# A change to a kernel

A Trainium2 kernel in raw Bass. Each change is traced through the code before it is run; then its result is given, and at the end why.

## The inputs

From the reference program:

~~~python
D_MODEL = 1024
BATCH = 1
SEQ = 256
DEPTH = 2
CHUNK = 64
WINDOW = 128
WINDOW_CHUNKS = WINDOW // CHUNK
EPS = 1e-6
NEG_INF = -1e30
N_Q_HEADS = 8
N_KV_HEADS = 2
HEAD_DIM = 64
ATTN_WIDTH = N_Q_HEADS * HEAD_DIM
KV_WIDTH = N_KV_HEADS * HEAD_DIM
GLA_HEADS = 4
GLA_WIDTH = D_MODEL - ATTN_WIDTH
GLA_HEAD_V = GLA_WIDTH // GLA_HEADS
GLA_KEY_WIDTH = GLA_WIDTH // 2
GLA_HEAD_K = GLA_KEY_WIDTH // GLA_HEADS
GATE_RANK = 16
GATE_TAU = 16.0
D_FF = 2816
IN_COLS = ATTN_WIDTH + 2 * KV_WIDTH + 2 * GLA_KEY_WIDTH + GLA_WIDTH + GATE_RANK + GLA_WIDTH
kernel_name = "hymba_swa_sink_gla_macaron"
_drawn_inputs = setup_inputs
def setup_inputs(seed: int = 0) -> dict:
    key = jax.random.key(seed)
    ks = jax.random.split(key, 24)
    nrm = lambda k, shape, scale: jax.random.normal(k, shape, jnp.float32) * scale
    gain = lambda k, shape: 1.0 + 0.02 * jax.random.normal(k, shape, jnp.float32)
    L, D, F = DEPTH, D_MODEL, D_FF
    return {
        "x": jax.random.normal(ks[0], (BATCH, SEQ, D), jnp.float32),
        "ffn1_norm": gain(ks[1], (L, D)),
        "ffn1_w_gate": nrm(ks[2], (L, D, F), D ** -0.5),
        "ffn1_w_up": nrm(ks[3], (L, D, F), D ** -0.5),
        "ffn1_w_down": nrm(ks[4], (L, F, D), F ** -0.5),
        "mix_norm": gain(ks[5], (L, D)),
        "w_in": nrm(ks[6], (L, D, IN_COLS), D ** -0.5),
        "attn_sinks": nrm(ks[7], (L, N_Q_HEADS), 0.5),
        "attn_out_norm": gain(ks[8], (L, ATTN_WIDTH)),
        "gla_gate_up": nrm(ks[9], (L, GATE_RANK, GLA_KEY_WIDTH), GATE_RANK ** -0.5),
        "gla_gate_bias": nrm(ks[10], (L, GLA_KEY_WIDTH), 0.1),
        "gla_out_norm": gain(ks[11], (L, GLA_HEAD_V)),
        "w_out": nrm(ks[12], (L, D, D), D ** -0.5),
        "ffn2_norm": gain(ks[13], (L, D)),
        "ffn2_w_gate": nrm(ks[14], (L, D, F), D ** -0.5),
        "ffn2_w_up": nrm(ks[15], (L, D, F), D ** -0.5),
        "ffn2_w_down": nrm(ks[16], (L, F, D), F ** -0.5),
        "final_norm": gain(ks[17], (D,)),
    }
def setup_inputs(seed=0):
    import zlib
    import numpy as np
    out = dict(_drawn_inputs(seed))
    spreads = {}
    factors = {'ffn1_norm': 3.634,
     'attn_out_norm': 13.384,
     'gla_gate_bias': 2.728,
     'gla_out_norm': 20.429,
     'ffn2_norm': 6.114,
     'final_norm': 8.248,
     'attn_sinks': 4.845}
    for name, (base, spread) in spreads.items():
        noise = np.random.default_rng([zlib.crc32(name.encode()), seed]).standard_normal(out[name].shape)
        drawn = base * np.exp(spread * noise) if base else spread * noise
        out[name] = __import__('jax').numpy.asarray(drawn.astype(out[name].dtype))
    for name, factor in factors.items():
        out[name] = (out[name] * factor).astype(out[name].dtype)
    return out
~~~

## The kernel

This version passes the check below. Parts that the changes do not touch are left out, as marked.

~~~python
from contextlib import ExitStack
import concourse.bass as bass
from concourse import mybir
F32 = mybir.dt.float32
F32R = mybir.dt.float32r
I32 = mybir.dt.int32
ALU = mybir.AluOpType
ACT = mybir.ActivationFunctionType
AX = mybir.AxisListType
P = 128
SEQ = 256
D = 1024
DEPTH = 2
KT = D // P
TT = SEQ // P
FF = 2816
UC = 256
GROUPS = FF // UC
FT = UC // P
CHUNK = 64
NCH = SEQ // CHUNK
HEADS = 8
HD = 64
GH = 4
DK = 64
RANK = 16
TAU = 16.0
EPS = 1e-6
SLOT = KT * UC
WIDE = UC + RANK
C_Q, C_K = 0, 512
C_QG, C_KG, C_VG, C_RG = 768, 1024, 1280, 1808
G_MIX, G_FFN2, G_NEXT = 0, KT, 2 * KT
G_ATT = 3 * KT
G_BIAS = G_ATT + 4
G_GLA = G_BIAS + 2
G_SINK = G_GLA + 1
G_UP = G_SINK + HEADS
NPAR = G_UP + 256
SEEN = 320
K_DIST, K_MASK, K_ID = 0, SEEN, SEEN + P
NCST = K_ID + P
FU = 3 * GROUPS
MU = 15
LU = 2 * FU + MU
FFN_TURN = (0, (FU + MU) // 3)
MIX_TURN = FU // 3
TURNS = LU // 3
FIRST = [(0,), (1,), (2, 3), (4, 5), (6, 7)]
LAST = len(FIRST) - 1
QUEUED = 2
WO_K = [(0,), (1,), (2, 3), (4,), (5,), (6, 7)]
WIDTH = [SLOT, KT * WIDE] + [SLOT] * 7 + [D * len(ks) for ks in WO_K]
(M_KV, M_V1, M_Q0, M_Q1, M_QG, M_KG, M_V0, M_R0, M_R1, M_WO) = range(10)
PAIRED = [M_Q0, M_Q1, M_WO, M_WO + 1, M_WO + 2]
BLOCKS = ((1, 64, 192), (0, 256, 128))
ST = 1
WARM = 11
SETS = 4
KEEP = 10
ENDS = [(0, 2), (2, 4), (4, 5), (5, 6), (6, 8)]
RS = 8
MAGIC = float(0x5F3759DF)
def head(s):
    return s // 2 + 4 * (s % 2)
def trunk(nc, xt, par_d, gain0_d, cst_d, fg, fu, fd, w_in, w_out, out):
    ctx = ExitStack()
    with ctx:
        def sb(name, shape, dt=F32):
            return ctx.enter_context(nc.sbuf_tensor(name, shape, dt))
        def sem(name):
            return ctx.enter_context(nc.semaphore(name))
        raw = sb("raw", [P, 3, KT * WIDE])
        whi = sb("whi", [P, 3, KT * WIDE], F32R)
        wlo = sb("wlo", [P, 3, KT * WIDE], F32R)
        resid = sb("resid", [P, KT, SEQ])
        rs_v = sb("rs_v", [P, 8])
# ... lines 78 to 83 left out
        sqsum_a = sb("sqsum_a", [P, SEQ])
        par = sb("par", [P, NPAR])
        gain0 = sb("gain0", [P, KT])
        cst = sb("cst", [P, NCST])
        ones = sb("ones", [P, P])
        unread = sb("unread", [P, 2])
        keep = sb("keep", [P, SEQ])
        rs_a = sb("rs_a", [P, 8])
        rs_y = sb("rs_y", [P, 8])
        rcol = sb("rcol", [P, TT])
        rB = sb("rB", [P, SEQ])
        work = sb("work", [P, 4 * FT, SEQ])
        a32, s32, u32, h32 = (work[:, FT * i:FT * (i + 1), :] for i in range(4))
        mx = sb("mx", [P, HEADS, 2])
        sb("gap_h", [P, 32])
        h_parts = sb("h_parts", [P, 4, FT, SEQ], F32R)
        hhi = [h_parts[:, i] for i in range(2)]
        hlo = [h_parts[:, 2 + i] for i in range(2)]
        kv = sb("kv", [P, 2, SEQ])
        qT = sb("qT", [P, 4, SEQ])
        lr_tok = sb("lr_tok", [P, TT, RANK])
        glr = sb("glr", [RANK, SEQ])
        va = sb("va", [P, TT, P])
        z = sb("z", [P, 2, SEQ])
        az = sb("az", [P, 2, SEQ])
        la = sb("la", [P, 2, SEQ])
        bb = sb("bb", [P, 2, SEQ])
        bd = sb("bd", [P, 2, SEQ])
        eb = sb("eb", [P, 2, SEQ])
        enb = sb("enb", [P, 2, SEQ])
        qe = sb("qe", [P, 2, SEQ])
        kg = sb("kg", [P, 2, SEQ])
        ke = sb("ke", [P, 2, SEQ])
        kend = sb("kend", [P, 2, SEQ])
        ket = sb("ket", [P, 4, P])
        S = sb("S", [P, HEADS, 3 * P])
        PT = sb("PT", [P, HEADS, 3 * P])
# ... lines 121 to 123 left out
        L = sb("L", [P, HEADS, 2])
# ... lines 125 to 127 left out
        AT = sb("AT", [P, 8, P])
# ... lines 129 to 134 left out
        def o_tile(tt, h):
            return ps[1 + h % 2][:, tt * UC + h // 2 * P:tt * UC + (h // 2 + 1) * P]
# ... lines 137 to 139 left out
        ps = [ctx.enter_context(nc.psum_tensor(f"ps{i}", [P, 512], F32)) for i in range(8)]
        acc = [ps[4 + i][:, :].rearrange("p (m t) -> p m t", m=2) for i in range(4)]
        def tiles(bank):
            return ps[bank][:, :].rearrange("p (m t) -> p m t", m=2)
        def split_views(slot, width, halves):
            r, h, lo = raw[:, slot, 0:width], whi[:, slot, 0:width], wlo[:, slot, 0:width]
            if halves:
                r = r.rearrange("p (h n c) -> p h n c", h=2, c=HD)
                h, lo = (w.rearrange("p (n h c) -> p h n c", h=2, c=HD) for w in (h, lo))
            return r, h, lo
        ident = cst[:, K_ID:K_ID + P]
# ... lines 151 to 163 left out
        s_gain0 = sem("gain0_loaded")
        s_par = sem("par_loaded")
        s_cst = sem("cst_loaded")
        s_set = sem("buffers_set")
        s_keep = sem("keep_set")
        table_in = sem("table_in")
        hi_done = sem("hi_done")
        lo_done = sem("lo_done")
        unit_done = sem("unit_done")
        acc_pair = sem("acc_pair")
        resid_up = sem("resid_up")
        xhi_done = sem("xhi_done")
        xlo_done = sem("xlo_done")
        sq_done = sem("sq_done")
        sum_step = sem("sum_step")
        pool_sum = sem("pool_sum")
        r_copied = sem("r_copied")
        sqsum_done = sem("sqsum_done")
        ss_done = sem("ss_done")
        rs_step = sem("rs_step")
        eps_in = sem("eps_in")
        rb_ps = sem("rb_ps")
        rb_done = sem("rb_done")
        a_done, silu_done, u_done, h_done, hhi_done, hlo_done = (
            sem(n) for n in ("a_done", "silu_done", "u_done", "h_done", "hhi_done", "hlo_done"))
        kv_ev, lr_tok_ev, lr_ps, lr_ev, q_ev = (sem(n) for n in ("kv_ev", "lr_tok_ev", "lr_ps", "lr_ev", "q_ev"))
        vt_ps, va_ev, logit_ps = sem("vt_ps"), sem("va_ev"), sem("logit_ps")
        z_ev, gate_act, lg_done, la_done, b_done, bd_done = (
            sem(n) for n in ("z_ev", "gate_act", "lg_done", "la_done", "b_done", "bd_done"))
        eb_done, enb_done, eend_done = sem("eb_done"), sem("enb_done"), sem("eend_done")
        qg_ev, qe_done, kg_ev, ke_done, kend_done = (
            sem(n) for n in ("qg_ev", "qe_done", "kg_ev", "ke_done", "kend_done"))
        sc_ps, S_ev, max_done, soft_step, nm_done, ds_done = (
            sem(n) for n in ("sc_ps", "S_ev", "max_done", "soft_step", "nm_done", "ds_done"))
        exp_done, es_done, inv_step, pn_done = (
            sem(n) for n in ("exp_done", "es_done", "inv_step", "pn_done"))
        ket_ps, ket_ev, pt_ps, pt_ev, pv_ps, at_ev = (
            sem(n) for n in ("ket_ps", "ket_ev", "pt_ps", "pt_ev", "pv_ps", "at_ev"))
        v_ev, A_ps, A_ev, upd_ps, st_done = (sem(n) for n in ("v_ev", "A_ps", "A_ev", "upd_ps", "st_done"))
        sg_done, o_ps, og_done, og_ps = (sem(n) for n in ("sg_done", "o_ps", "og_done", "og_ps"))
        asq_done, asum_done, ass_done, rA_ps = (
# ... lines 205 to 211 left out
        def first_piece(q, u, ks, signal):
            w, c = ((fg[0], 0), (fu[0], 0), (fg[0], UC), (fu[0], UC))[u]
            q.dma_start(raw[:, u % 3, ks[0] * UC:(ks[-1] + 1) * UC].rearrange("p (k c) -> p k c", k=len(ks)),
                        w[0, ks[0] * P:(ks[-1] + 1) * P, c:c + UC].rearrange("(k p) c -> p k c", p=P)
                        ).then_inc(signal, 16)
        @block.sync
        def _(sp):
            def load(slot, turn, src, width, shape):
                sp.wait_ge(lo_done, 3 * turn + slot - 2)
                sp.sem_inc(waits_met, 1)
                dst = raw[:, slot, 0:width]
                if shape:
                    dst = dst.rearrange(*shape[0], **shape[1])
                sp.dma_start(dst, src).then_inc(loaded[slot], 16)
            by_k = (("p (k c) -> p k c",), dict(k=KT))
            by_f = (("p (k c) -> p k c",), dict(k=FT))
            def up_unit(w, l, g):
                return w[bass.ds(l, 1), :, bass.ds(g * UC, UC)].rearrange("a (k p) c -> p (a k) c", p=P)
            def down_unit(w, l, g):
                return w[bass.ds(l, 1), bass.ds(g * UC, UC), :].rearrange("a (k p) c -> p (a k) c", p=P)
            def group0(f, l, turn):
                load(0, turn, up_unit(fg[f], l, 0), SLOT, by_k)
                load(1, turn, up_unit(fu[f], l, 0), SLOT, by_k)
            def group(f, l, g, turn):
                load(2, turn + g - 1, up_unit(fg[f], l, g), SLOT, by_k)
                load(0, turn + g, up_unit(fu[f], l, g), SLOT, by_k)
                load(1, turn + g, down_unit(fd[f], l, g - 1), SLOT, by_f)
# ... lines 239 to 252 left out
            for l in range(DEPTH):
# ... lines 254 to 258 left out
                sp.sem_inc(waits_met, 1)
                sp.dma_start(par[:, :], par_d[bass.ds(l, 1), :, :].rearrange("a p n -> p (a n)")).then_inc(s_par, 16)
                with sp.Fori(2, GROUPS) as g:
                    group(0, l, g, t0)
# ... lines 263 to 306 left out
        def _(pe):
            def three(o, w_hi, w_lo, x_hi, x_lo, start, stop):
                pe.matmul(o, w_hi, x_hi, start=start, stop=False, skip_group_check=True)
                pe.matmul(o, w_hi, x_lo, start=False, stop=False, skip_group_check=True)
                return pe.matmul(o, w_lo, x_hi, start=False, stop=stop, skip_group_check=True)
            def split_ready(slot, turn):
                pe.wait_ge(lo_done, 3 * turn + slot + 1)
            def weights(slot, k, per, a, n):
                return (whi[:, slot, k * per + a:k * per + a + n], wlo[:, slot, k * per + a:k * per + a + n])
            def sum_of(m, alone):
                return tiles(2)[:, 0, :] if alone and m == KT - 1 else acc[m // 2][:, m % 2, :]
            def up_tile(o, slot, ft):
                for k in range(KT):
                    w_hi, w_lo = weights(slot, k, UC, ft * P, P)
                    last = three(o, w_hi, w_lo, xhi[:, k, :], xlo[:, k, :], k == 0, k == KT - 1)
                return last
            def up(slot, turn, bank):
                split_ready(slot, turn)
                for ft in range(FT):
                    last = up_tile(tiles(bank)[:, ft, :], slot, ft)
                last.then_inc(unit_done, 1)
# ... lines 328 to 340 left out
            def finish(slot, turn, per_k, x_hi, x_lo):
                split_ready(slot, turn)
                for m in range(KT):
                    for n, (h, lo) in enumerate(zip(x_hi, x_lo)):
                        w_hi, w_lo = weights(slot, n, per_k, m * P, P)
                        last = three(sum_of(m, False), w_hi, w_lo, h, lo, False, n == len(x_hi) - 1)
                    if m == KT - 1:
                        last.then_inc(unit_done, 1)
                    elif m % 2:
                        last.then_inc(acc_pair, 1)
            def finish_two(turn, grp):
                def add(m, slot, ft, stop=False):
                    w_hi, w_lo = weights(slot, ft, D, m * P, P)
                    return three(sum_of(m, True), w_hi, w_lo, hhi[slot - 1][:, ft, :], hlo[slot - 1][:, ft, :], False, stop)
# ... lines 355 to 369 left out
            def square_sums(v):
                pe.wait_ge(sqsum_done, v + 1)
                for t in range(TT):
                    last = pe.matmul(ps[3][:, t:t + 1], sqsum[:, t * P:(t + 1) * P], ones[:, 0:1],
                                     start=True, stop=True, skip_group_check=True)
                last.then_inc(ss_done, 1)
            def spread(o, call, y, n):
                pe.wait_ge(rs_step, RS * (call + 1))
                for i in range(n):
                    last = pe.transpose(o[i // 4][:, i % 4 * P:(i % 4 + 1) * P], y[:, i:i + 1].to_broadcast([P, P]), ident)
                return last
            def half_rows(bank):
                for _ in range(2):
                    pe.matmul(ps[bank][:, 0:P], ident[0:HD, :], ident[0:HD, :],
                              start=True, stop=True, skip_group_check=True)
            def spread_r(call, y):
                spread([ps[3][:, 256:512]], call, y, TT).then_inc(rb_ps, 1)
            def up_pairs(bank, slot, v):
                for p in range(KT // 2):
                    for ft in range(FT):
                        for k in (2 * p, 2 * p + 1):
                            if ft == 0:
                                pe.wait_ge(xlo_done, KT * v + k + 1)
                            w_hi, w_lo = weights(slot, k, UC, ft * P, P)
                            last = three(tiles(bank)[:, ft, :], w_hi, w_lo, xhi[:, k, :], xlo[:, k, :],
                                         k == 0 and ft == 0, k == KT - 1)
                last.then_inc(unit_done, 1)
            def piece_hi(u, p, bank):
                if p < LAST:
                    pe.wait_ge(hi_piece, 3 * p + u + 1)
                else:
                    pe.wait_ge(hi_done, u + 1)
                for k in FIRST[p]:
                    for ft in range(FT):
                        pe.matmul(tiles(bank)[:, ft, :], weights(u, k, UC, ft * P, P)[0], xhi[:, k, :],
                                  start=k == 0 and ft == 0, stop=False, skip_group_check=True)
# ... lines 406 to 451 left out
            def begin_ffn(v, t):
                split_ready(0, t)
                up_pairs(2, 0, v)
                split_ready(1, t)
                pe.wait_ge(resid_up, 4 * (v + 1))
                up_tile(tiles(7)[:, 0, :], 1, 0)
                square_sums(v)
                up_tile(tiles(7)[:, 1, :], 1, 1).then_inc(unit_done, 1)
# ... lines 460 to 497 left out
            def project(i, t, o, between=None):
                slot, turn = i % 3, t + i // 3
                split_ready(slot, turn)
                for ft in range(FT):
                    last = up_tile(o[:, ft, :], slot, ft)
                    if ft == 0 and between:
                        between()
                last.then_inc(unit_done, 1)
            def project_tokens(i, t, outs, between=None):
                slot, turn = i % 3, t + i // 3
                split_ready(slot, turn)
                per = WIDTH[i] // KT
                for tt in range(TT):
                    for k in range(KT):
                        w_hi, w_lo = weights(slot, k, per, 0, per)
                        x = slice(tt * P, (tt + 1) * P)
                        last = three(outs[tt], xhi[:, k, x], xlo[:, k, x], w_hi, w_lo, k == 0, k == KT - 1)
                    if tt == 0 and between:
                        between()
                last.then_inc(unit_done, 1)
            def scores(s, l):
                j, b, bank = s // 2, HD * (s % 2), 5 + s % 3
                if s >= 3:
                    pe.wait_ge(S_ev, HEADS * l + s - 2)
                for t, a, n in BLOCKS:
                    last_key = (t + 1) * P
                    last = pe.matmul(ps[bank][:, a:a + n], qT[b:b + HD, j, t * P:(t + 1) * P],
                                     kv[b:b + HD, 0, last_key - n:last_key],
                                     start=True, stop=True, skip_group_check=True)
                last.then_inc(sc_ps, 1)
            def turn_probs(s, l):
                bank = 5 + s % 3
                pe.wait_ge(pn_done, HEADS * l + s + 1)
                if s < 3:
                    pe.wait_ge(S_ev, HEADS * (l + 1))
                else:
                    pe.wait_ge(pt_ev, HEADS * l + s - 2)
                for b in range(3):
                    last = pe.transpose(ps[bank][:, b * P:(b + 1) * P], S[:, s, b * P:(b + 1) * P], ident)
                last.then_inc(pt_ps, 1)
            def mix(l):
                t = l * TURNS + MIX_TURN
                v = 3 * l + 1
                ev = l + 1
                split_ready(0, t)
                up_pairs(0, 0, v)
                project_tokens(M_V1, t, [ps[1][:, 0:WIDE], ps[2][:, 0:WIDE]], lambda: square_sums(v))
                pe.wait_ge(resid_up, 4 * (v + 1))
                spread_r(5 * l + 1, rcol)
                def rank_tokens():
                    pe.wait_ge(rb_done, v + 1)
                    pe.wait_ge(lr_tok_ev, 2 * ev)
                    for tt in range(TT):
                        last = pe.transpose(ps[3][0:RANK, tt * P:(tt + 1) * P], lr_tok[:, tt, :], ident)
                    last.then_inc(lr_ps, 1)
                project(M_Q0, t, tiles(7), rank_tokens)
                pe.wait_ge(kv_ev, ev)
                pe.wait_ge(lr_ev, ev)
                for tt in range(TT):
                    last = pe.transpose(ps[3][:, tt * P:(tt + 1) * P], kv[:, 1, tt * P:(tt + 1) * P], ident)
                last.then_inc(vt_ps, 1)
                pe.wait_ge(s_par, 16 * (l + 1))
                for j in range(2):
                    last = pe.matmul(tiles(4)[:, j, :], par[0:RANK, G_UP + j * P:G_UP + (j + 1) * P], glr[:, :],
                                     start=True, stop=True, skip_group_check=True)
                last.then_inc(logit_ps, 1)
                project(M_Q1, t, tiles(0))
                pe.wait_ge(q_ev, 2 * l + 1)
                for s in range(3):
                    scores(s, l)
                pe.wait_ge(v_ev, 4 * l + 2)
                project(M_QG, t, tiles(1))
                pe.wait_ge(q_ev, 2 * l + 2)
                for s in range(3, 6):
                    scores(s, l)
                project(M_KG, t, tiles(2))
                for s in range(6, HEADS):
                    scores(s, l)
                project_tokens(M_V0, t, [ps[0][:, 0:UC], ps[0][:, UC:2 * UC]])
# ... lines 577 to 591 left out
                for j in range(2):
                    for tt in range(TT):
                        last = pe.transpose(ps[1][:, (2 * j + tt) * P:(2 * j + tt + 1) * P],
                                            kend[:, j, tt * P:(tt + 1) * P], ident)
                last.then_inc(ket_ps, 1)
                for s in range(HEADS):
# ... lines 598 to 627 left out
                def attention_sums():
                    pe.wait_ge(asum_done, ev)
                    for tt in range(TT):
                        last = pe.matmul(ps[3][:, tt:tt + 1], sqsum_a[:, tt * P:(tt + 1) * P], ones[:, 0:1],
                                         start=True, stop=True, skip_group_check=True)
                    last.then_inc(ass_done, 1)
# ... lines 634 to 677 left out
            pe.sem_inc(unit_done, ST)
            pe.wait_ge(s_set, 1)
            for _ in range(WARM):
                pe.matmul(ps[3][:, 0:P], ones[:, :], ones[:, :], start=True, stop=True, skip_group_check=True)
            pe.wait_ge(s_set, SETS)
            for l in range(DEPTH):
                ffn(0, l)
# ... lines 685 to 689 left out
            def column_sums(squares, first=False, last=False):
                for t in range(TT):
                    done = pe.matmul(ps[3][:, t:t + 1], squares[:, t * P:(t + 1) * P], ones[:, 0:1],
                                     start=first and t == 0, stop=last, skip_group_check=True)
                return done
            def tile_sums(m, **flags):
                pe.wait_ge(sq_done, 2 * (3 * DEPTH - 1) + m - 2)
                return column_sums(sq[:, m, :], **flags)
# ... lines 698 to 706 left out
        def _(act):
            def split_hi(slot, turn, width=SLOT, halves=False):
                act.wait_ge(loaded[slot], 16 * (turn if slot else turn - 1))
                act.wait_ge(unit_done, ST + 3 * turn + slot - 2)
                r, h, _ = split_views(slot, width, halves)
                nc.scalar.activation(h, r, ACT.Copy).then_inc(hi_done, 1)
            def first_hi(u, p):
                act.wait_ge(s_piece[u][p], 16)
                c = slice(FIRST[p][0] * UC, (FIRST[p][-1] + 1) * UC)
                nc.scalar.activation(whi[:, u, c], raw[:, u, c], ACT.Copy
                                     ).then_inc(hi_piece if p < LAST else hi_done, 1)
            def fourth_hi(p):
                act.wait_ge(s_fourth[p], 16)
                if p + 1 < LAST:
                    act.wait_ge(first_free, p + 2)
                else:
                    act.wait_ge(unit_done, ST + 1)
                c = slice(2 * p * UC, (2 * p + 2) * UC)
                nc.scalar.activation(whi[:, 0, c], raw[:, 0, c], ACT.Copy
                                     ).then_inc(hi_piece if p < KT // 2 - 1 else hi_done, 1)
            def half_hi(ft):
                act.wait_ge(loaded[1], 16)
                act.wait_ge(unit_done, ST + 2)
                c = slice(ft * D, (ft + 1) * D)
                nc.scalar.activation(whi[:, 1, c], raw[:, 1, c], ACT.Copy).then_inc(hi_done if ft else half_up, 1)
            def gains(v, gain):
                for p in range(KT // 2):
                    act.wait_ge(resid_up, 4 * v + p + 1)
                    for m in (2 * p, 2 * p + 1):
                        nc.scalar.activation(xhi[:, m, :], resid[:, m, :], ACT.Copy,
                                             scale=gain[:, m:m + 1]).then_inc(xhi_done, 1)
            def squares():
                for half in range(2):
                    four = slice(4 * half, 4 * half + 4)
                    nc.scalar.activation(sq[:, four, :], resid[:, four, :], ACT.Square).then_inc(sq_done, 1)
            def silu(n):
                act.wait_ge(a_done, n + 1)
                nc.scalar.activation(s32[:, :, :], a32[:, :, :], ACT.Silu).then_inc(silu_done, 1)
            def h_hi(hb, n, turn=None):
                act.wait_ge(h_done, n + 1)
                if turn is not None:
                    act.wait_ge(unit_done, ST + 3 * turn + 2)
                nc.scalar.activation(hhi[hb][:, :, :], h32[:, :, :], ACT.Copy).then_inc(hhi_done, 1)
            def ffn(f, l, after):
                t = l * TURNS + FFN_TURN[f]
# ... lines 752 to 773 left out
            def mix(l):
                t = l * TURNS + MIX_TURN
                ev = l + 1
                def split_mix(i):
                    if i in PAIRED:
                        in_slot = [u for u in PAIRED if u % 3 == i % 3]
                        act.wait_ge(half_loaded[i % 3], 16 * (len(in_slot) * l + in_slot.index(i) + 1))
                    split_hi(i % 3, t + i // 3, WIDTH[i], halves=i in (M_Q0, M_Q1))
                def v_out(i, outs):
                    act.wait_ge(unit_done, ST + 3 * t + i + 1)
                    h = UC * (i == M_V1)
                    for tt in range(TT):
                        nc.scalar.activation(vg[:, tt, h:h + UC], outs[tt], ACT.Copy, scale=rcol[:, tt:tt + 1]
                                             ).then_inc(v_ev, 1)
                split_mix(2)
                squares()
                split_mix(3)
                act.wait_ge(rs_step, RS * (5 * l + 2))
                act.wait_ge(unit_done, ST + 3 * t + M_V1 + 1)
                for tt in range(TT):
                    nc.scalar.activation(lr_tok[:, tt, :], ps[1 + tt][:, UC:WIDE], ACT.Copy,
                                         scale=rcol[:, tt:tt + 1]).then_inc(lr_tok_ev, 1)
                v_out(M_V1, [ps[1][:, 0:UC], ps[2][:, 0:UC]])
                split_mix(4)
                act.wait_ge(vt_ps, ev)
                nc.scalar.copy(va[:, :, :].rearrange("p a b -> p (a b)"), ps[3][:, 0:2 * P]).then_inc(va_ev, 1)
                act.wait_ge(logit_ps, ev)
                for j in range(2):
                    nc.scalar.activation(z[:, j, :], tiles(4)[:, j, :], ACT.Identity,
                                         bias=par[:, G_BIAS + j:G_BIAS + j + 1]).then_inc(z_ev, 1)
                act.wait_ge(z_ev, 2 * ev)
                nc.scalar.activation(az[:, :, :], z[:, :, :], ACT.Abs).then_inc(gate_act, 1)
                split_mix(5)
                act.wait_ge(gate_act, 2 * l + 1)
                nc.scalar.activation(az[:, :, :], az[:, :, :], ACT.Exp, scale=-1.0).then_inc(gate_act, 1)
                act.wait_ge(gate_act, 2 * l + 2)
                nc.scalar.activation(az[:, :, :], az[:, :, :], ACT.Ln, bias=1.0).then_inc(lg_done, 1)
                split_mix(6)
                act.wait_ge(b_done, 2 * ev)
                nc.scalar.activation(eb[:, :, :], bb[:, :, :], ACT.Exp, scale=1.0 / TAU).then_inc(eb_done, 1)
                nc.scalar.activation(enb[:, :, :], bb[:, :, :], ACT.Exp, scale=-1.0 / TAU).then_inc(enb_done, 1)
                act.wait_ge(bd_done, ev)
                nc.scalar.activation(bd[:, :, :], bd[:, :, :], ACT.Exp, scale=1.0 / TAU).then_inc(eend_done, 1)
                split_mix(7)
                def exps(half):
                    act.wait_ge(nm_done, 2 * l + half + 1)
                    for s in range(4 * half, 4 * half + 4):
                        for tt, a, n in BLOCKS:
                            e = nc.scalar.activation(S[:, s, a:a + n], S[:, s, a:a + n], ACT.Exp,
                                                     bias=nm[:, s, tt:tt + 1], accum_out=L[:, s, tt:tt + 1])
                        e.then_inc(exp_done, 1)
                    act.wait_ge(ds_done, 2 * l + half + 1)
                    nc.scalar.activation(es[:, 4 * half:4 * half + 4, :], ds[:, 4 * half:4 * half + 4, :],
                                         ACT.Exp).then_inc(es_done, 1)
                def probs_out(s):
                    act.wait_ge(pt_ps, HEADS * l + s + 1)
                    nc.scalar.copy(PT[:, s, :], ps[5 + s % 3][:, 0:3 * P]).then_inc(pt_ev, 1)
# ... lines 831 to 847 left out
                def gate_out(i):
                    act.wait_ge(unit_done, ST + 3 * t + i + 1)
                    c = UC * (i == M_R1)
                    for tt in range(TT):
                        nc.scalar.activation(sg_tok[:, tt, c:c + UC], ps[0][:, tt * UC:(tt + 1) * UC], ACT.Silu,
                                             scale=rcol[:, tt:tt + 1]).then_inc(sg_done, 1)
                gate_out(M_R0)
                split_mix(10)
# ... lines 856 to 870 left out
                for b in range(2):
                    act.wait_ge(og_ps, 2 * l + b + 1)
                    nc.scalar.activation(xhi[:, 4 + 2 * b:6 + 2 * b, :], tiles(3 * b), ACT.Copy,
                                         scale=par[:, G_GLA:G_GLA + 1]).then_inc(mhi_done, 1)
                split_mix(14)
            for p in range(QUEUED):
                first_piece(act, 0, FIRST[p], s_piece[0][p])
            act.wait_ge(s_set, SETS)
            nc.scalar.activation(unread[:, :], ones[:, 0:2], ACT.Silu).then_inc(table_in, 1)
            act.wait_ge(s_gain0, 16)
            for p, ks in enumerate(FIRST):
                act.wait_ge(s_x[p], 16)
                for m in ks:
                    nc.scalar.activation(xhi[:, m, :], resid[:, m, :], ACT.Copy,
                                         scale=gain0[:, m:m + 1]).then_inc(xhi_done, 1)
                for u in range(3):
                    first_hi(u, p)
# ... lines 888 to 891 left out
            for l in range(DEPTH):
                t0 = l * TURNS
                def to_mixer():
                    split_hi(0, t0 + MIX_TURN, WIDTH[0])
                    split_hi(1, t0 + MIX_TURN, WIDTH[1])
                    act.wait_ge(s_par, 16 * (l + 1))
                    gains(3 * l + 1, par[:, G_MIX:G_MIX + KT])
                ffn(0, l, to_mixer)
# ... lines 900 to 906 left out
                def to_next():
                    if l < DEPTH - 1:
                        split_hi(0, t0 + TURNS)
                        split_hi(1, t0 + TURNS)
                        gains(3 * l + 3, par[:, G_NEXT:G_NEXT + KT])
                        split_hi(2, t0 + TURNS)
                        squares()
                ffn(1, l, to_next)
            v = 3 * DEPTH
            def scaled(m):
                nc.scalar.activation(work[:, m, :], resid[:, m, :], ACT.Copy,
                                     scale=par[:, G_NEXT + m:G_NEXT + m + 1]).then_inc(scaled_done, 1)
            for n, ms in enumerate(((0, 1), (2, 3), (4, 5), (6,), (7,))):
                act.wait_ge(resid_up, 4 * v + n + 1)
# ... lines 921 to 931 left out
        def _(dve):
            def split_lo(slot, turn, width=SLOT, halves=False):
                dve.wait_ge(hi_done, 3 * turn + slot + 1)
                r, h, lo = split_views(slot, width, halves)
                nc.vector.tensor_tensor(lo, r, h.bitcast(F32), ALU.subtract).then_inc(lo_done, 1)
            def gain_lo(v, m, gain):
                dve.wait_ge(xhi_done, KT * v + m + 1)
                nc.vector.scalar_tensor_tensor(out=xlo[:, m, :], in0=resid[:, m, :], scalar=gain[:, m:m + 1],
                                               in1=xhi[:, m, :].bitcast(F32), op0=ALU.mult, op1=ALU.subtract
                                               ).then_inc(xlo_done, 1)
            def first_lo(u, p):
                if p < LAST:
                    dve.wait_ge(hi_piece, 3 * p + u + 1)
                else:
                    dve.wait_ge(hi_done, u + 1)
                c = slice(FIRST[p][0] * UC, (FIRST[p][-1] + 1) * UC)
                nc.vector.tensor_tensor(wlo[:, u, c], raw[:, u, c], whi[:, u, c].bitcast(F32), ALU.subtract
                                        ).then_inc(lo_piece if p < LAST else lo_done, 1)
            def fourth_lo(p):
                if p < KT // 2 - 1:
                    dve.wait_ge(hi_piece, 3 * LAST + p + 1)
                else:
                    dve.wait_ge(hi_done, 4)
                c = slice(2 * p * UC, (2 * p + 2) * UC)
                nc.vector.tensor_tensor(wlo[:, 0, c], raw[:, 0, c], whi[:, 0, c].bitcast(F32), ALU.subtract
                                        ).then_inc(lo_piece if p < KT // 2 - 1 else lo_done, 1)
            def half_lo(ft):
                if ft:
                    dve.wait_ge(hi_done, 5)
                else:
                    dve.wait_ge(half_up, 1)
                c = slice(ft * D, (ft + 1) * D)
                nc.vector.tensor_tensor(wlo[:, 1, c], raw[:, 1, c], whi[:, 1, c].bitcast(F32), ALU.subtract
                                        ).then_inc(lo_done if ft else half_split, 1)
            def residual(v, last_unit, scale, gain):
                for p in range(KT // 2):
                    if p < 3:
# ... lines 969 to 982 left out
                def then(k, ins):
                    ins.then_inc(rs_step, 1)
                    if k < RS:
                        dve.wait_ge(rs_step, base + k)
# ... lines 987 to 999 left out
            def add_eps(o, x, y, count):
                return nc.vector.scalar_tensor_tensor(out=o, in0=x, scalar=EPS * count / P, in1=y,
                                                      op0=ALU.add, op1=ALU.add)
            def norm_r(v, call, y):
                dve.wait_ge(ss_done, v + 1)
                rsqrt(call, ps[3][:, 0:TT], TT, D, y[:, 0:TT])
            def flat(a, b):
                return sq[:, a:b, :].rearrange("p m t -> p (m t)")
            def sum_squares(v, steps):
                dve.wait_ge(sq_done, 2 * v)
                nc.vector.tensor_tensor(flat(0, 4), flat(0, 4), flat(4, 8), ALU.add).then_inc(sum_step, 1)
                dve.wait_ge(sum_step, steps + 1)
                nc.vector.tensor_tensor(flat(0, 2), flat(0, 2), flat(2, 4), ALU.add).then_inc(sum_step, 1)
                dve.wait_ge(sum_step, steps + 2)
                add_eps(sqsum[:, :], sq[:, 0, :], sq[:, 1, :], D).then_inc(sqsum_done, 1)
            def norm_b(v):
                dve.wait_ge(rb_ps, v + 1)
                nc.vector.tensor_copy(rB[:, :], ps[3][:, 256:512]).then_inc(rb_done, 1)
            def r_tiles(n):
                return rB[:, :].unsqueeze(1).to_broadcast([P, n, SEQ])
            def gate_out(n, unit, bank=0):
                dve.wait_ge(unit_done, ST + unit + 1)
                nc.vector.tensor_tensor(a32[:, :, :], tiles(bank), r_tiles(2), ALU.mult).then_inc(a_done, 1)
            def up_out(n, unit, bank=1):
                dve.wait_ge(unit_done, ST + unit + 1)
                nc.vector.tensor_tensor(u32[:, :, :], tiles(bank), r_tiles(2), ALU.mult).then_inc(u_done, 1)
                dve.wait_ge(u_done, n + 1)
                dve.wait_ge(silu_done, n + 1)
                nc.vector.tensor_tensor(h32[:, :, :], s32[:, :, :], u32[:, :, :], ALU.mult).then_inc(h_done, 1)
            def h_lo(hb, n):
                dve.wait_ge(hhi_done, n + 1)
                nc.vector.tensor_tensor(hlo[hb][:, :, :], h32[:, :, :], hhi[hb][:, :, :].bitcast(F32),
                                        ALU.subtract).then_inc(hlo_done, 1)
            def ffn(f, l, v, after):
                t = l * TURNS + FFN_TURN[f]
# ... lines 1035 to 1070 left out
            def mix(l):
                t = l * TURNS + MIX_TURN
                v = 3 * l + 1
                ev = l + 1
                def split_mix(i):
                    split_lo(i % 3, t + i // 3, WIDTH[i], halves=i in (M_Q0, M_Q1))
                def done(i):
                    dve.wait_ge(unit_done, ST + 3 * t + i + 1)
                sum_squares(v, 7 * l + 3)
                split_mix(2)
                norm_r(v, 5 * l + 1, rcol)
                split_mix(3)
                norm_b(v)
                dve.wait_ge(rb_done, v + 1)
                done(M_KV)
                nc.vector.tensor_tensor(kv[:, :, :], tiles(0), r_tiles(2), ALU.mult).then_inc(kv_ev, 1)
                split_mix(4)
                dve.wait_ge(lr_ps, ev)
                nc.vector.tensor_copy(glr[:, :], ps[3][0:RANK, 0:SEQ]).then_inc(lr_ev, 1)
                def q_out(half, bank):
                    nc.vector.scalar_tensor_tensor(out=qT[:, 2 * half:2 * half + 2, :], in0=tiles(bank),
                                                   scalar=HD ** -0.5, in1=r_tiles(2), op0=ALU.mult, op1=ALU.mult
                                                   ).then_inc(q_ev, 1)
                done(M_Q0)
                q_out(0, 7)
                split_mix(5)
                done(M_Q1)
                q_out(1, 0)
                def biased(s):
                    dve.wait_ge(sc_ps, HEADS * l + s + 1)
                    nc.vector.scalar_tensor_tensor(out=S[:, s, 64:384], in0=dist, scalar=2.0 ** -(head(s) + 1),
                                                   in1=ps[5 + s % 3][:, 64:384], op0=ALU.mult, op1=ALU.add
                                                   ).then_inc(S_ev, 1)
                for s in range(3):
# ... lines 1105 to 1107 left out
                nc.vector.scalar_tensor_tensor(out=la[:, :, :], in0=z[:, :, :], scalar=0.0, in1=az[:, :, :],
                                               op0=ALU.min, op1=ALU.subtract).then_inc(la_done, 1)
                dve.wait_ge(la_done, ev)
                for j in range(2):
# ... lines 1112 to 1114 left out
                for j in range(2):
                    b4 = bb[:, j, :].rearrange("p (c t) -> p c t", c=NCH)
                    d = nc.vector.tensor_tensor(bd[:, j, :].rearrange("p (c t) -> p c t", c=NCH),
                                                b4[:, :, CHUNK - 1:CHUNK].to_broadcast([P, NCH, CHUNK]), b4,
                                                ALU.subtract)
                d.then_inc(bd_done, 1)
                sink = par[:, G_SINK:G_SINK + HEADS].unsqueeze(2).to_broadcast([P, HEADS, 2])
                def maxima(half):
                    h = slice(4 * half, 4 * half + 4)
                    n = 2 * l + half
                    dve.wait_ge(S_ev, HEADS * l + 4 * half + 4)
# ... lines 1126 to 1202 left out
                for b in range(2):
                    two = slice(2 * b, 2 * b + 2)
                    dve.wait_ge(mhi_done, 4 * l + b + 1)
                    nc.vector.tensor_tensor(at_parts[:, 1, two, :], at32[:, two, :], at_parts[:, 0, two, :].bitcast(F32),
                                            ALU.subtract).then_inc(mlo_done, 1)
                dve.wait_ge(osq_done, 2 * ev)
                nc.vector.tensor_scalar(rs_v[:, :], osum[:, :], EPS * P, None, ALU.add).then_inc(eps_in, 1)
# ... lines 1210 to 1213 left out
                for tt in range(TT):
                    for h in range(GH):
                        c = slice(h * P, (h + 1) * P)
                        e = nc.vector.scalar_tensor_tensor(out=o_tok[:, tt, c], in0=o_tile(tt, h),
                                                           scalar=rs_y[:, GH * tt + h:GH * tt + h + 1],
# ... lines 1219 to 1222 left out
                for b in range(2):
                    dve.wait_ge(mhi_done, 4 * l + b + 3)
                    for f in range(2):
                        m = 4 + 2 * b + f
                        e = nc.vector.scalar_tensor_tensor(out=xlo[:, m, :], in0=tiles(3 * b)[:, f, :],
                                                           scalar=par[:, G_GLA:G_GLA + 1],
                                                           in1=xhi[:, m, :].bitcast(F32), op0=ALU.mult, op1=ALU.subtract)
                    e.then_inc(mlo_done, 1)
                split_mix(13)
                split_mix(14)
            nc.vector.memset(ones[:, :], 1.0).then_inc(s_set, 1)
            nc.vector.memset(AT[:, :, :], 0.0).then_inc(s_set, 1)
            nc.vector.memset(keep[:, :], 1.0).then_inc(s_keep, 1)
            dve.wait_ge(s_keep, 1)
            nc.vector.memset(keep[:, :].rearrange("p (c t) -> p c t", c=NCH)[:, :, 0:1], 0.0).then_inc(s_set, 1)
            nc.vector.memset(S[:, :, 0:64], 0.0).then_inc(s_set, 1)
            dve.wait_ge(s_set, SETS)
            dve.wait_ge(s_gain0, 16)
            for p, ks in enumerate(FIRST):
                dve.wait_ge(s_x[p], 16)
                for m in ks:
                    gain_lo(0, m, gain0)
                for u in range(3):
                    first_lo(u, p)
                if p >= 2:
                    dve.wait_ge(first_sq, p + 1)
                    if p > 2:
                        dve.wait_ge(sum_step, p - 2)
                    nc.vector.tensor_tensor(flat(0, 2), flat(0, 2), flat(ks[0], ks[-1] + 1), ALU.add
                                            ).then_inc(sum_step, 1)
            dve.wait_ge(sum_step, 3)
            add_eps(sqsum[:, :], sq[:, 0, :], sq[:, 1, :], D).then_inc(sqsum_done, 1)
            dve.sem_inc(resid_up, KT // 2)
            dve.wait_ge(s_cst, 16)
            for l in range(DEPTH):
                t0 = l * TURNS
                t1 = t0 + FFN_TURN[1]
                def to_mixer():
                    split_lo(0, t0 + MIX_TURN, WIDTH[0])
                    dve.wait_ge(s_par, 16 * (l + 1))
                    residual(3 * l + 1, 3 * (t0 + MIX_TURN) - 1, 0.5, par[:, G_MIX:G_MIX + KT])
                    split_lo(1, t0 + MIX_TURN, WIDTH[1])
                def to_next():
                    if l < DEPTH - 1:
                        split_lo(0, t0 + TURNS)
                        residual(3 * l + 3, 3 * (t0 + TURNS) - 1, 0.5, par[:, G_NEXT:G_NEXT + KT])
                        split_lo(1, t0 + TURNS)
                        sum_squares(3 * l + 3, 7 * l + 8)
                        split_lo(2, t0 + TURNS)
# ... lines 1272 to 1280 left out
            def last_residual(a, b, bank):
                x = resid[:, a:b, :]
                nc.vector.scalar_tensor_tensor(out=x, in0=tiles(bank)[:, 0:b - a, :], scalar=0.5, in1=x,
                                               op0=ALU.mult, op1=ALU.add).then_inc(resid_up, 1)
# ... lines 1285 to 1306 left out
            def add(o, a, b):
                return nc.gpsimd.tensor_tensor(o, a, b, ALU.add)
            def flat(a, b):
                return sq[:, a:b, :].rearrange("p m t -> p (m t)")
# ... lines 1311 to 1321 left out
def _layouts(a):
    import numpy as np
    def tiles(g):
        return np.ascontiguousarray(g.reshape(-1, P).T)
    x = np.ascontiguousarray(a["x"][0].T.reshape(KT, P, SEQ).transpose(1, 0, 2))
    par = np.zeros((DEPTH, P, NPAR), np.float32)
    for l in range(DEPTH):
        par[l, :, G_MIX:G_MIX + KT] = tiles(a["mix_norm"][l])
        par[l, :, G_FFN2:G_FFN2 + KT] = tiles(a["ffn2_norm"][l])
        par[l, :, G_NEXT:G_NEXT + KT] = tiles(a["ffn1_norm"][l + 1] if l + 1 < DEPTH else a["final_norm"])
        att = a["attn_out_norm"][l].reshape(2, 4, HD)
        par[l, :, G_ATT:G_ATT + 4] = att.transpose(0, 2, 1).reshape(P, 4)
        par[l, :, G_BIAS:G_BIAS + 2] = tiles(a["gla_gate_bias"][l])
        par[l, :, G_GLA] = a["gla_out_norm"][l]
        par[l, :, G_SINK:G_SINK + HEADS] = a["attn_sinks"][l][[head(s) for s in range(HEADS)]][None, :]
        par[l, 0:RANK, G_UP:G_UP + 256] = a["gla_gate_up"][l]
    return x, par, tiles(a["ffn1_norm"][0])
def _constants():
    import numpy as np
    c = np.zeros((P, NCST), np.float32)
    for tt, a, n in BLOCKS:
        q = tt * P + np.arange(P)[:, None]
        k = (tt + 1) * P - n + np.arange(n)[None, :]
        back = q // CHUNK - k // CHUNK
        a += K_DIST - BLOCKS[0][1]
        c[:, a:a + n] = np.where((back == 0) | (back == 1), -np.abs(q - k), -3e38)
    i = np.arange(P)
    c[:, K_MASK:K_MASK + P] = (i[:, None] // CHUNK == i[None, :] // CHUNK) & (i[:, None] <= i[None, :])
    c[:, K_ID:K_ID + P] = i[:, None] == i[None, :]
    return c
def kernel(**inputs):
# ... lines 1353 to 1355 left out
    a = {k: np.asarray(v) for k, v in inputs.items()}
    x, par, gain0 = _layouts(a)
    arrays = {"xt": x, "par": par, "gain0": gain0, "cst": _constants()}
    weights = ["ffn1_w_gate", "ffn2_w_gate", "ffn1_w_up", "ffn2_w_up", "ffn1_w_down", "ffn2_w_down", "w_in", "w_out"]
    for n in weights:
        arrays[n] = np.ascontiguousarray(a[n])
    nc = bacc.Bacc("TRN2", target_bir_lowering=False, num_devices=1)
    ap = {n: nc.dram_tensor(f"in_{n}", v.shape, F32, kind="ExternalInput").ap() for n, v in arrays.items()}
    out = nc.dram_tensor("out_x", (P, KT, SEQ), F32, kind="ExternalOutput").ap()
    w = [ap[n] for n in weights]
    trunk(nc, ap["xt"], ap["par"], ap["gain0"], ap["cst"], w[0:2], w[2:4], w[4:6], w[6], w[7], out)
    r = run(nc, [{f"in_{n}": v for n, v in arrays.items()}], core_ids=[0])
    y = np.asarray(r.results[0]["out_x"])
    return np.ascontiguousarray(y.transpose(1, 0, 2).reshape(D, SEQ).T)[None]
~~~

## The check

Each version is built for the chip and then run in the instruction-level simulator with its race detector on. The run must end, and the outputs must be finite and agree with the reference within bounds. A version can fail by a data race, a semaphore race, a deadlock, NaN or inf, wrong values, a read of memory that it has not written, or a refusal by the build. The simulator fills memory that was never written with NaN and refuses most reads of bytes that still belong to an earlier tile.

## Change 1, to the kernel above

~~~diff
--- before.py
+++ after.py
@@ -53,10 +53,12 @@
 WIDTH = [SLOT, KT * WIDE] + [SLOT] * 7 + [D * len(ks) for ks in WO_K]
 (M_KV, M_V1, M_Q0, M_Q1, M_QG, M_KG, M_V0, M_R0, M_R1, M_WO) = range(10)
 PAIRED = [M_Q0, M_Q1, M_WO, M_WO + 1, M_WO + 2]
+STEP = 32
+STACK = 3 * STEP
 BLOCKS = ((1, 64, 192), (0, 256, 128))
 ST = 1
 WARM = 11
-SETS = 4
+SETS = 5
 KEEP = 10
 ENDS = [(0, 2), (2, 4), (4, 5), (5, 6), (6, 8)]
 RS = 8
@@ -101,8 +103,9 @@
         hlo = [h_parts[:, 2 + i] for i in range(2)]
         kv = sb("kv", [P, 2, SEQ])
         qT = sb("qT", [P, 4, SEQ])
-        lr_tok = sb("lr_tok", [P, TT, RANK])
-        glr = sb("glr", [RANK, SEQ])
+        lr_tok = sb("lr_tok", [P, TT, STACK])
+        glr = sb("glr", [STACK, SEQ], F32R)
+        up_w = sb("up_w", [STACK, 256], F32R)
         va = sb("va", [P, TT, P])
         z = sb("z", [P, 2, SEQ])
         az = sb("az", [P, 2, SEQ])
@@ -186,7 +189,9 @@
         rb_done = sem("rb_done")
         a_done, silu_done, u_done, h_done, hhi_done, hlo_done = (
             sem(n) for n in ("a_done", "silu_done", "u_done", "h_done", "hhi_done", "hlo_done"))
-        kv_ev, lr_tok_ev, lr_ps, lr_ev, q_ev = (sem(n) for n in ("kv_ev", "lr_tok_ev", "lr_ps", "lr_ev", "q_ev"))
+        kv_ev, lr_hi, lr_lo, lr_ps, lr_ev, q_ev = (
+            sem(n) for n in ("kv_ev", "lr_hi", "lr_lo", "lr_ps", "lr_ev", "q_ev"))
+        up_step = sem("up_step")
         vt_ps, va_ev, logit_ps = sem("vt_ps"), sem("va_ev"), sem("logit_ps")
         z_ev, gate_act, lg_done, la_done, b_done, bd_done = (
             sem(n) for n in ("z_ev", "gate_act", "lg_done", "la_done", "b_done", "bd_done"))
@@ -546,9 +551,10 @@
                 spread_r(5 * l + 1, rcol)
                 def rank_tokens():
                     pe.wait_ge(rb_done, v + 1)
-                    pe.wait_ge(lr_tok_ev, 2 * ev)
+                    pe.wait_ge(lr_hi, 4 * ev)
+                    pe.wait_ge(lr_lo, 2 * ev)
                     for tt in range(TT):
-                        last = pe.transpose(ps[3][0:RANK, tt * P:(tt + 1) * P], lr_tok[:, tt, :], ident)
+                        last = pe.transpose(ps[3][0:STACK, tt * P:(tt + 1) * P], lr_tok[:, tt, :], ident)
                     last.then_inc(lr_ps, 1)
                 project(M_Q0, t, tiles(7), rank_tokens)
                 pe.wait_ge(kv_ev, ev)
@@ -556,9 +562,9 @@
                 for tt in range(TT):
                     last = pe.transpose(ps[3][:, tt * P:(tt + 1) * P], kv[:, 1, tt * P:(tt + 1) * P], ident)
                 last.then_inc(vt_ps, 1)
-                pe.wait_ge(s_par, 16 * (l + 1))
+                pe.wait_ge(up_step, 2 * ev)
                 for j in range(2):
-                    last = pe.matmul(tiles(4)[:, j, :], par[0:RANK, G_UP + j * P:G_UP + (j + 1) * P], glr[:, :],
+                    last = pe.matmul(tiles(4)[:, j, :], up_w[:, j * P:(j + 1) * P], glr[:, :],
                                      start=True, stop=True, skip_group_check=True)
                 last.then_inc(logit_ps, 1)
                 project(M_Q1, t, tiles(0))
@@ -790,9 +796,10 @@
                 split_mix(3)
                 act.wait_ge(rs_step, RS * (5 * l + 2))
                 act.wait_ge(unit_done, ST + 3 * t + M_V1 + 1)
-                for tt in range(TT):
-                    nc.scalar.activation(lr_tok[:, tt, :], ps[1 + tt][:, UC:WIDE], ACT.Copy,
-                                         scale=rcol[:, tt:tt + 1]).then_inc(lr_tok_ev, 1)
+                for n in (0, 2):
+                    for tt in range(TT):
+                        nc.scalar.activation(lr_tok[:, tt, n * STEP:n * STEP + RANK].bitcast(F32R), ps[1 + tt][:, UC:WIDE],
+                                             ACT.Copy, scale=rcol[:, tt:tt + 1]).then_inc(lr_hi, 1)
                 v_out(M_V1, [ps[1][:, 0:UC], ps[2][:, 0:UC]])
                 split_mix(4)
                 act.wait_ge(vt_ps, ev)
@@ -1084,9 +1091,20 @@
                 dve.wait_ge(rb_done, v + 1)
                 done(M_KV)
                 nc.vector.tensor_tensor(kv[:, :, :], tiles(0), r_tiles(2), ALU.mult).then_inc(kv_ev, 1)
+                for tt in range(TT):
+                    dve.wait_ge(lr_hi, 4 * l + tt + 1)
+                    nc.vector.scalar_tensor_tensor(out=lr_tok[:, tt, STEP:STEP + RANK], in0=ps[1 + tt][:, UC:WIDE],
+                                                   scalar=rcol[:, tt:tt + 1], in1=lr_tok[:, tt, 0:RANK],
+                                                   op0=ALU.mult, op1=ALU.subtract).then_inc(lr_lo, 1)
                 split_mix(4)
+                dve.wait_ge(s_par, 16 * (l + 1))
+                nc.vector.tensor_copy(up_w[:, :], par[0:STACK, G_UP:G_UP + 256]).then_inc(up_step, 1)
+                dve.wait_ge(up_step, 2 * l + 1)
+                low = slice(2 * STEP, STACK)
+                nc.vector.tensor_tensor(up_w[low, :], par[low, G_UP:G_UP + 256], up_w[low, :].bitcast(F32),
+                                        ALU.subtract).then_inc(up_step, 1)
                 dve.wait_ge(lr_ps, ev)
-                nc.vector.tensor_copy(glr[:, :], ps[3][0:RANK, 0:SEQ]).then_inc(lr_ev, 1)
+                nc.vector.tensor_copy(glr[:, :], ps[3][0:STACK, 0:SEQ]).then_inc(lr_ev, 1)
                 def q_out(half, bank):
                     nc.vector.scalar_tensor_tensor(out=qT[:, 2 * half:2 * half + 2, :], in0=tiles(bank),
                                                    scalar=HD ** -0.5, in1=r_tiles(2), op0=ALU.mult, op1=ALU.mult
@@ -1236,6 +1254,7 @@
             dve.wait_ge(s_keep, 1)
             nc.vector.memset(keep[:, :].rearrange("p (c t) -> p c t", c=NCH)[:, :, 0:1], 0.0).then_inc(s_set, 1)
             nc.vector.memset(S[:, :, 0:64], 0.0).then_inc(s_set, 1)
+            nc.vector.memset(lr_tok[:, :, :], 0.0).then_inc(s_set, 1)
             dve.wait_ge(s_set, SETS)
             dve.wait_ge(s_gain0, 16)
             for p, ks in enumerate(FIRST):
@@ -1334,7 +1353,8 @@
         par[l, :, G_BIAS:G_BIAS + 2] = tiles(a["gla_gate_bias"][l])
         par[l, :, G_GLA] = a["gla_out_norm"][l]
         par[l, :, G_SINK:G_SINK + HEADS] = a["attn_sinks"][l][[head(s) for s in range(HEADS)]][None, :]
-        par[l, 0:RANK, G_UP:G_UP + 256] = a["gla_gate_up"][l]
+        for n in range(3):
+            par[l, n * STEP:n * STEP + RANK, G_UP:G_UP + 256] = a["gla_gate_up"][l]
     return x, par, tiles(a["ffn1_norm"][0])
 def _constants():
     import numpy as np
~~~

### Trace

1. The diff, hunk by hunk.
- Constants: `STEP = 32`, `STACK = 96`, `SETS` 4 to 5 (`s_set`).
- Buffers: `lr_tok` becomes [128, 2, 96] F32, `glr` [96, 256] F32R, new `up_w` [96, 256] F32R.
- Semaphores: `lr_tok_ev` is replaced by `lr_hi` and `lr_lo`; `up_step` is new.
- PE `rank_tokens`: waits on `lr_hi`, `lr_lo`; transposes into `ps[3][0:96, ...]`.
- PE logit matmul: `s_par` wait replaced by `up_step >= 2 * ev`; operands `up_w`, `glr`; output `tiles(4)`.
- ACT: four copies from `ps[1 + tt][:, UC:WIDE]` into `lr_tok` columns 0:16 and 64:80, written as F32R.
- DVE: two low-part instructions reading `ps[1 + tt][:, UC:WIDE]` into `lr_tok` columns 32:48; two instructions that build `up_w`; the `glr` copy widened to 96 partitions.
- DVE start: a memset of `lr_tok`, incrementing `s_set`.
- Host: `gla_gate_up` placed at `par` rows 0:16, 32:48, 64:80.

2. `s_set`. DVE increments it for `ones`, `AT`, the `keep` columns, `S` and now `lr_tok`: five, equal to `SETS`. PE, ACT and DVE each run `wait_ge(s_set, SETS)` before the layers. Are the gap columns 16:32, 48:64, 80:96 of `lr_tok` written before the transpose reads them? The memset writes them, and PE's wait for 5 orders it. ACT's writes into `lr_tok` follow its own wait for 5.

3. The arithmetic. After the transpose, `glr` rows 0:16 hold hi, 32:48 lo, 64:80 hi, zeros elsewhere. `up_w` rows 0:16 and 32:48 hold the rounded weight; rows 64:96 become `par - up_w`, the low weight, and zero at rows 80:96 because `par` starts as `np.zeros`. The contraction over 96 rows gives w_hi·x_hi + w_hi·x_lo + w_lo·x_hi, the three terms of `three`. Both matmul operands are F32R and start at partition 0. In the subtraction both SBUF inputs start at partition 64 and span 32 partitions, one quadrant. The values are right if the order is right.

4. Counts of `lr_hi` and `lr_lo`. ACT order in layer 0: (n=0, tt=0) gives 1, (0, 1) gives 2, (2, 0) gives 3, (2, 1) gives 4. Layer 1 gives 5 to 8. DVE waits for `4 * l + tt + 1`: 1, 2, then 5, 6, which are the writers of `lr_tok[:, tt, 0:RANK]`, its `in1`. PE waits for `lr_hi >= 4 * ev` (4, 8) and `lr_lo >= 2 * ev` (2, 4), the full counts. Each semaphore has one incrementing engine. The SBUF side of `lr_tok` is ordered; the columns ACT writes for n=2 (64:80) are disjoint from DVE's 0:16 and 32:48.

5. PSUM banks 1 and 2. `project_tokens(M_V1, t, [ps[1][:, 0:WIDE], ps[2][:, 0:WIDE]], ...)` writes them, and ACT waits `unit_done >= ST + 3 * t + M_V1 + 1` before reading; DVE inherits that through `lr_hi`. ACT's stream, with no wait between the instructions:
- A1 reads `ps[1][:, 256:272]`, `lr_hi` = 1
- A2 reads `ps[2][:, 256:272]`, `lr_hi` = 2
- A3 reads `ps[1][:, 256:272]`, `lr_hi` = 3
- A4 reads `ps[2][:, 256:272]`, `lr_hi` = 4
- `v_out(M_V1, ...)` reads `ps[1][:, 0:256]`, then `ps[2][:, 0:256]`; its `unit_done` wait is already met.

DVE's D0 waits for `lr_hi >= 1` and reads `ps[1][:, 256:272]`; D1 waits for `lr_hi >= 2` and reads `ps[2][:, 256:272]`. All span 128 partitions, so all four quadrants.

6. Is D0 ordered against A3 and the `v_out` read of bank 1? D0 comes after A1 only. For A3 to come after D0, ACT would need a wait on `lr_lo`; the ACT code from the copies to `v_out` has none. For D0 to come after A3 and `v_out`, DVE would need `v_ev` or a later ACT signal. DVE's earlier waits are `hi_done` in `split_mix(3)` (ACT's `split_mix(3)` precedes A1), `rb_ps`, `rb_done` and `done(M_KV)`; none follows A3. `split_mix(4)` on DVE, which waits for ACT's split after `v_out`, is placed after D0 and D1. So D0 is unordered against A3 and `v_out` on bank 1, and D1 against A4 and `v_out` on bank 2.

7. Does a read against a read count? The Trainium skill, "PSUM — Partial Sum Buffer", states that two engines on the same bank and quadrant at once raise `PSUM_COLLISION`, that a ScalarE read with a VectorE read is included, whether the bytes are the same or disjoint columns, and that colliding readers mostly get wrong data. Before the change only ACT read these banks in this window. The missing order holds on every schedule, first in layer 0; D0 is released just as ACT moves through A2 to A3. This is a PSUM bank conflict.

8. Is the next PE write to banks 1 and 2 ordered after D0 and D1? `project(M_QG, t, tiles(1))` and `project(M_KG, t, tiles(2))` come after `rank_tokens`, where PE waited for `lr_lo >= 2 * ev`, and after `wait_ge(v_ev, 4 * l + 2)`. Closed by those two waits.

9. `up_w` and the removed `s_par` wait. PE's logit matmul no longer reads `par`. DVE waits `s_par >= 16 * (l + 1)`, copies (`up_step` 1), waits for `2 * l + 1`, subtracts (2); layer 1 gives 3 and 4; PE waits for 2 and 4. Can layer 1's copy overwrite `up_w` while layer 0's matmul reads it? DVE passes `done(M_Q1)` in layer 0, signalled by a matmul after the logit matmuls, and the Trainium skill, "TensorE: Matmul & The Clock Gate", says matmuls end in program order. The wait that guards the reload of `par` is in lines left out.

10. Bank 3 and `glr`. PE waits `rb_done` before the wider transposes; DVE waits `lr_ps`; PE waits `lr_ev` before the `kv` transposes and the logit matmul. Rows 0:96, columns 0:256 are all written by the two transposes. `rcol` is read by D0 after ACT's `rs_step` wait, through `lr_hi`.

11. A cycle? PE in `rank_tokens` needs `lr_lo`; D0 needs `lr_hi`, `done(M_KV)` and `rb_done`, none of which needs PE work from `project(M_Q0, ...)` on. ACT's A1 follows `split_mix(3)`, which waits for unit 0 only. DVE's `up_step` work follows `split_mix(4)`, whose ACT side waits for unit 1. No wait depends on a later PE step.

12. Build. Growth per partition: `lr_tok` 128 to 768 bytes, `up_w` 1024 bytes, `glr` unchanged, 1664 bytes; the total cannot be formed with allocations left out. Semaphores rise by two net. D0 takes one PSUM tensor input, which is allowed. On the transpose reading as F32 bytes written through an F32R view, the Trainium skill does not say.

13. Weighing. Counts, values and initialisation close. A build refusal is possible but rests on nothing printed. The open fault is certain in the printed lines: DVE's reads of `ps[1]` and `ps[2]` are unordered against ACT's n=2 copies and `v_out` on the same banks. The forecast is a data race, as a PSUM bank conflict in layer 0's mixer.

Verdict before the run: it fails with a data race (chance of passing: 17 in 100).

### Result

The version failed with a data race.

~~~text
PsumBankConflict: PSUM bank conflict (core 0): DVE READ(ps1) and the earlier Activation READ(ps1) both use PSUM bank 1, partitions 0-31, and nothing orders them: the earlier instruction is Activation instruction #106 and engine DVE is only synchronized with Activation instructions through #102.
Prior Instruction I-4418 : ACT Activation wait:S[unit_done]>=36 out=[dt.float32@vg_set+256:[[1024, 128], [1, 256]]] in=[dt.float32@ps1_set:[[512, 128], [1, 256]], 0, dt.float32@rcol_set:[[2, 128], [1, 1]], 0] func=ActivationFunctionType.Copy  update:S[v_ev]++1
Current Instruction I-5207 : DVE TensorScalarPtr wait:S[lr_hi]>=1 out=[dt.float32@lr_tok_set+32:[[192, 128], [1, 16]]] in=[dt.float32@ps1_set+256:[[512, 128], [1, 16]], dt.float32@rcol_set:[[2, 128], [1, 1]], dt.float32@lr_tok_set:[[192, 128], [1, 16]]] op0=AluOpType.mult reverse0=False op1=AluOpType.subtract reverse1=False apply_transpose=False is_tensor_scalar_addr=False is_scalar_tensor_tensor=True is_tensor_tensor_scan=False negate_second_output=False  update:S[lr_lo]++1
~~~

## Trying a fix

Steps 5 to 7 found this: DVE I-5207 is D0, released by `lr_hi`>=1; Activation #102 is A1 and #106 (I-4418) is `v_out` on `ps1`. D0 and D1 need to follow both `v_out` reads; `v_ev` 4 * l + 2 signals the second, after A3 and A4.

~~~diff
--- before.py
+++ after.py
@@ -1092,4 +1092,5 @@
                 done(M_KV)
                 nc.vector.tensor_tensor(kv[:, :, :], tiles(0), r_tiles(2), ALU.mult).then_inc(kv_ev, 1)
+                dve.wait_ge(v_ev, 4 * l + 2)
                 for tt in range(TT):
                     dve.wait_ge(lr_hi, 4 * l + tt + 1)
~~~

Each `v_out` adds two to `v_ev`, so 2 and 6 mark the end of ACT's reads of banks 1 and 2. Those reads need only `M_V1`, finished before PE's `rank_tokens`, and nothing DVE does later, so no cycle appears. PE's next writes to these banks still follow `lr_lo`. The remaining risk is a second fault hidden so far: the F32R build of `up_w`, or the reload of `par`, whose guard lies in left-out lines. Passing is likely. Chance of passing: 87 in 100.

The patched version passed the check.

The run confirms that `v_ev` orders D0 and D1 after `v_out` without a deadlock; the patched version was not run on a chip. The patch cures the fault and keeps the whole change. It gives up overlap of D0 with the bank 2 `v_out`, and leaves the `lr_hi` waits redundant. "need only `M_V1`" is false: ACT first waits for `rs_step` and passes `split_mix(3)`, without a cycle.

## Why change 1 failed

The Trainium skill, "PSUM — Partial Sum Buffer", gives the rule that decides the case: two engines must not use one bank and quadrant at once, even as two readers on disjoint columns. In the original kernel `v_out` was safe because DVE did not read these banks in that window. On a chip an overlap would raise `PSUM_COLLISION`, and the colliding readers mostly get wrong data, per the same page (not run).

The trace in hindsight. Step 6 decided it, and step 7 supplied the read-against-read rule. One clause of step 7 does not hold: D0 is not released by `lr_hi` alone "just as ACT moves through A2 to A3", because in DVE's order it also follows `norm_b`, `rb_done`, `done(M_KV)` and the `kv` product. The verdict does not rest on that timing. The conflicts with the n=2 copies and on bank 2 were not reported; the wait in the patched version orders those reads too. Step 12's doubt is settled: the build accepted F32 reads of bytes written through an F32R view, the added space and the semaphores. Step 9 left the guard on reloading `par` to left-out lines; the patched version keeps the `up_w` lines unchanged and shows no race in the simulator.

To carry over. When a change gives a PSUM bank a second reading engine, list every access of the first engine to the same bank and quadrant after the instruction that releases the second, whatever the columns. A wait on the first evacuation does not order the later reads, and a ScalarE read and a VectorE read of one bank and quadrant collide if they overlap in time.
